# A change to a kernel

A Trainium2 kernel in raw Bass. Each change is traced through the code before it is run; then its result is given, and at the end why.

## The inputs

From the reference program:

~~~python
D_MODEL = 1024
BATCH = 1
SEQ = 128
DEPTH = 2
DEC_BATCH = 1
DEC_SEQ = 256
PAST_LEN = 128
GRID_W = 64
CONV_DIM = 256
CONV_WIDTH = 3
NA_HEADS = 4
NA_HEAD_DIM = 64
NA_DIM = NA_HEADS * NA_HEAD_DIM
NA_WIN_ROWS = 8
NA_WIN_COLS = 16
ML_HEADS = 4
ML_HEAD_DIM = 128
ML_DIM = ML_HEADS * ML_HEAD_DIM
ML_CHUNK = 64
N_DIRS = 2
N_GROUPS = 4
EXPERTS_PER_GROUP = 4
N_EXPERTS = N_GROUPS * EXPERTS_PER_GROUP
TOP_K = 2
EXPERT_FF = 512
ROPE_BASE = 10000.0
ATTN_BLOCK = 128
EPS = 1e-6
N_MOD = 6
SPLIT_POINTS = (CONV_DIM, 2 * CONV_DIM, 3 * CONV_DIM,
                3 * CONV_DIM + NA_DIM, 3 * CONV_DIM + 2 * NA_DIM, 3 * CONV_DIM + 3 * NA_DIM,
                3 * CONV_DIM + 3 * NA_DIM + ML_DIM, 3 * CONV_DIM + 3 * NA_DIM + 2 * ML_DIM,
                3 * CONV_DIM + 3 * NA_DIM + 3 * ML_DIM, 3 * CONV_DIM + 3 * NA_DIM + 4 * ML_DIM)
IN_COLS = 3 * CONV_DIM + 3 * NA_DIM + 4 * ML_DIM + 2 * N_DIRS * ML_HEADS
MIX_DIM = CONV_DIM + NA_DIM + ML_DIM
~~~

The reference program's inputs, by name, type and shape:

~~~text
x_prompt: float32 [1, 128, 1024]
x_sample: float32 [1, 256, 1024]
cache_k: float32 [1, 2, 128, 4, 64]
cache_v: float32 [1, 2, 128, 4, 64]
state_C: float32 [1, 2, 2, 4, 128, 128]
state_n: float32 [1, 2, 2, 4, 128]
state_m: float32 [1, 2, 2, 4]
c: float32 [1, 1024]
c_ctx: float32 [1024]
w_mod: float32 [2, 1024, 6144]
b_mod: float32 [2, 6144]
ln1_g: float32 [2, 1024]
w_in: float32 [2, 1024, 3600]
conv_w: float32 [2, 3, 256]
na_rpb: float32 [2, 4, 15, 31]
ml_gate_b: float32 [2, 2, 2, 4]
ml_norm_g: float32 [2, 512]
w_out: float32 [2, 1024, 1024]
ln2_g: float32 [2, 1024]
w_rg: float32 [2, 1024, 4]
b_rg: float32 [2, 4]
w_re: float32 [2, 1024, 16]
b_re: float32 [2, 16]
w_gate: float32 [2, 16, 1024, 512]
w_up: float32 [2, 16, 1024, 512]
w_down: float32 [2, 16, 512, 1024]
final_g: float32 [1024]
~~~

## The kernel

This version passes the check below. Parts that the changes do not touch are left out, as marked.

~~~python
from contextlib import ExitStack
import numpy as np
import concourse.bass as bass
from concourse import mybir
ALU = mybir.AluOpType
ACT = mybir.ActivationFunctionType
F32 = mybir.dt.float32
F32R = mybir.dt.float32r
I32 = mybir.dt.int32
AX = mybir.AxisListType
P = 128
BIG = 2.0 ** 100
# ... lines 13 to 19 left out
PAIRS = 8
OVERFLOW = 12
BANKS = 8
LAYERS = 2
RELBIAS_DIFFS = 7
C_IDENT, C_MEAN = 0, P
# ... lines 26 to 120 left out
class Banks:
# ... lines 122 to 124 left out
    def place(self, name, bank):
        assert name not in self.at
        self.at[name] = (bank, self.used[bank])
        self.used[bank] += 1
    def wait_free(self, pe, name):
        bank, n = self.at[name]
        if n > 0:
            pe.wait_ge(self.drained[bank], n)
    def wait_full(self, eng, name):
        bank, n = self.at[name]
        eng.wait_ge(self.full[bank], n + 1)
    def wait_drained(self, eng, name):
        bank, n = self.at[name]
        eng.wait_ge(self.drained[bank], n + 1)
# ... lines 139 to 142 left out
def place_products(bk, layer):
# ... lines 144 to 160 left out
    for kind, *args in mixing_steps(layer):
        if kind == "gate_parts":
            spread("gate_parts")
        elif kind == "gates":
            spread("gates", over=before_heads)
        elif kind == "by_token":
            spread(tuple(args), over=before_heads)
        elif kind == "by_feature":
            spread(("fm", *args), over=before_heads)
        elif kind == "mod":
            mod(*args)
        elif kind == "gate_columns":
            spread("rowsA", "rowsB", over=before_heads)
        elif kind == "old_keys":
            spread("old_keys", over=before_heads)
        elif kind == "turn":
            spread(("turn", *args), over=before_heads)
        elif kind == "context_scores":
            spread(("sp", 0), ("sp", 1), over=before_heads)
        elif kind == "scores":
            spread(*[("scores", 2 * args[0] + odd) for odd in range(2)], over=before_heads)
        elif kind == "context_turn":
            spread("pTc", over=before_heads)
        elif kind == "turn_probs":
            spread(*[("pT", 2 * args[0] + odd) for odd in range(2)], over=before_heads)
        elif kind == "context_values":
            bk.place(("o", 0), 6)
            bk.place(("o", 1), 7)
        elif kind == "decay":
# ... lines 190 to 195 left out
        elif kind == "read":
# ... lines 197 to 216 left out
    for j in range(PAIRS):
        bk.place(("G", j), 2)
        bk.place(("U", j), 3)
        if j == JOB_PAIR:
            bk.place(("job", "gu"), 1)
        bk.place(("selT", j), 0)
        if j == JOB_PAIR:
# ... lines 224 to 226 left out
        bk.place(("aT", j), 1)
        if j == JOB_PAIR:
            bk.place(("job", "aT"), 3)
# ... lines 230 to 233 left out
            for x in range(8 if part == 0 else 4):
                bk.place(("gB", part, x), 6 + x % 2)
        bk.place(("y", j, 0), 4)
        if j == PAIRS - 1:
# ... lines 238 to 249 stand in the diff
JOB_PAIR = 1
JOB_POSITION = 2 * JOB_PAIR
JOB_SIZE = 32
LOOP_AFTER = 2
LOOP_FULL = {name: n + 1 for n, name in enumerate(["lxg", "lgu", "lselT", "laT", "ly"] + [("lback", m) for m in BACK_ORDER])}
LOOP_ACT = {"lxg": 1, "silu": 2, "lselT": 3, "laT": 4, "ly": 5}
LOOP_DVE = {name: n + 1 for n, name in enumerate(["lgu"] + [("lback", m) for m in BACK_ORDER])}
LOOP_BANK = {"lxg": 0, "lgu": 2, "lselT": 1, "laT": 3, "ly": 6,
             **{("lback", m): (7, 0, 3, 1)[n % 4] for n, m in enumerate(BACK_ORDER)}}
DOWN_CHUNKS = [("D", 0, 0), ("D", 1, 0), ("D", 0, 1), ("D", 1, 1)]
PAIR_CHUNKS = [(which, s, upper) for which in "GU" for upper in range(2) for s in range(2)] + DOWN_CHUNKS
JOB_PAIR_CHUNKS = [(which, s, upper) for upper in range(2) for which in "GU" for s in range(2)] + DOWN_CHUNKS
LOOP_CHUNKS = [("G", 0), ("U", 0), ("G", 1), ("U", 1), ("D", 0), ("D", 1)]
STATIC = PAIRS * len(PAIR_CHUNKS)
ORDERED = JOB_PAIR * len(PAIR_CHUNKS)
BEFORE_LOOP = (LOOP_AFTER + 1) * len(PAIR_CHUNKS)
def chunk_at(n):
    j, i = divmod(n, len(PAIR_CHUNKS))
    return (j, i, *(JOB_PAIR_CHUNKS if j == JOB_PAIR else PAIR_CHUNKS)[i])
def number_of(j, *chunk):
    return j * len(PAIR_CHUNKS) + (JOB_PAIR_CHUNKS if j == JOB_PAIR else PAIR_CHUNKS).index(chunk)
# ... lines 271 to 278 left out
def interleaved(k, run):
    first = k // run * run * P + k % run
    return slice(first, first + (P - 1) * run + 1, run)
def stream_loads(layer):
    loads, mods_read = [], [0]
    def mod(which, c):
        if c % 4 == 3:
            loads.append((("mod", which, c), ("mod", which, c // 4)))
        else:
            mods_read[0] += 1
            loads.append((("mod", which, c), mods_read[0]))
# ... lines 290 to 292 left out
    for kind, *args in mixing_steps(layer):
        if kind == "mod":
            mod(*args)
        elif kind == "by_token" and args[1] == 0 and args[0] in ("mq", "mk", "mv", "mo"):
            loads.append((("in", args[0]), (args[0], 2)))
        elif kind == "by_feature" and args[0] in (6, 8, 0):
            loads.append((("in", {6: "hq", 8: "kv", 0: "bc"}[args[0]]),
# ... lines 300 to 302 left out
LAST_SUMMED, FIN_SUMMED = 3, 4
# ... lines 304 to 306 left out
SHARED_BY_LAYERS = ("hnorm_ready", "y_high_ready", "gate_slot_ready", "h2_high_ready", "wgp_ready", "fabs_ready", "fexp_ready", "rope_ready", "rowsin_ready",
# ... lines 308 to 313 left out
IN_COLUMN = {"bc": 0, "hq": 512, "kv": 1024, "mq": 1536, "mk": 2048, "mv": 2560, "mo": 3072}
class Layer:
    def __init__(self, sem, number, ring_loaded, chunk_loaded, shared):
        self.number = number
# ... lines 318 to 320 left out
        self.bk = Banks([s(f"full{b}") for b in range(BANKS)], [s(f"drained{b}") for b in range(BANKS)])
# ... lines 322 to 325 left out
        self.index = {name: i for i, (name, _) in enumerate(self.loads)}
# ... lines 327 to 336 left out
        self.y_high_ready = shared["y_high_ready"]
# ... lines 338 to 377 left out
    def wait_loaded(self, eng, name):
        i = self.index[name]
        eng.wait_ge(self.ring_loaded[i % RING], 16 * (self.ring_before[i % RING] + i // RING + 1))
    def buffer(self, name):
        return self.index[name] % RING
    def wait_load_read(self, eng, i):
        last = self.loads[i][1]
        if isinstance(last, int):
            eng.wait_ge(self.mod_read, last)
        else:
            self.bk.wait_full(eng, last)
    def wait_chunk_loaded(self, eng, n):
        slot = slot_of(n)
        before = self.number * sum(slot_of(i) == slot for i in range(STATIC))
        eng.wait_ge(self.chunk_loaded[slot], 16 * (before + sum(slot_of(i) == slot for i in range(n + 1))))
    def wait_chunk_read(self, eng, n):
        j, i, which, s, upper = chunk_at(n)
        if not upper:
            if j == JOB_PAIR:
                reads = {("G", 1): 1, ("U", 1): 2, ("G", 0): 4, ("U", 0): 4, ("D", 1): 5, ("D", 0): 6}[which, s]
            else:
                reads = 2 * "GUD".index(which) + s + 1
            eng.wait_ge(self.first_half_read, 6 * j + reads)
# ... lines 401 to 407 stand in the diff
        eng.wait_ge(self.loop_act, job * len(LOOP_ACT) + LOOP_ACT[name])
    def wait_loop_dve(self, eng, name, job):
        eng.wait_ge(self.loop_dve, job * len(LOOP_DVE) + LOOP_DVE[name])
    def wait_loop_chunk_read(self, eng, i, job):
        self.wait_loop_full(eng, "ly" if LOOP_CHUNKS[i][0] == "D" else "lgu", job)
    def wait_loop_chunk_loaded(self, eng, i, job):
        eng.wait_ge(self.loop_loaded[i], job * 16)
def build(nc, a, o):
    D, FF, NT, TILES, DEPTH = 1024, 512, 384, 3, 2
    KT = D // P
    IN_COLS = a["w_in"].shape[2]
    STREAMS = ((0, slice(0, P)), (1, slice(P, NT)))
    ISQ = 1.0 / float(np.sqrt(128.0))
    with ExitStack() as ctx:
        place = {}
        def sb(name, shape, dt=F32):
            place[name] = -(-nc.sbuf_base // 32) * 32
            return ctx.enter_context(nc.sbuf_tensor(name, shape, dt))
        def sem(name):
            return ctx.enter_context(nc.semaphore(name))
# ... lines 428 to 430 left out
        layers = [Layer(sem, n, ring_loaded, chunk_loaded, shared) for n in range(DEPTH)]
        xT = sb("xT", [P, KT, NT])
        hT = sb("hT", [P, KT, NT])
        mixT = sb("mixT", [P, KT, NT])
# ... lines 435 to 458 left out
        gate_parts = mixT[:, 1, :]
# ... lines 460 to 463 left out
        rows = mixT[0:64, 2:8, :]
# ... lines 465 to 477 left out
        mean = cst[:, C_MEAN:C_MEAN + P]
# ... lines 479 to 481 left out
        S = arena[:, 1024:2048].rearrange("p (b n) -> p b n", b=2)
# ... lines 483 to 493 left out
        aT = arena[:, 5728:6240]
# ... lines 495 to 508 left out
        squares = (mixT, zqk[:].rearrange("p t d -> p (t d)").rearrange("p (k n) -> p k n", k=KT))
# ... lines 510 to 516 left out
        h2_low = over("h2_low", "mixT", 0, [P, 3, 1024])
# ... lines 518 to 520 left out
        shift_split = over("shift_split", "mixT", 6 * NT, [P, 512])
        y_high = over("y_high", "hT", 0, [P, 1024])
        y_low = over("y_low", "hT", 1024, [P, 1024])
# ... lines 524 to 552 left out
        gate_slot = piece(1)
# ... lines 554 to 556 left out
        extra, upto, before, shift = (piece(16) for _ in range(4))
# ... lines 558 to 577 left out
        ps = [ctx.enter_context(nc.psum_tensor(f"ps{b}", [P, 512], F32)) for b in range(BANKS)]
# ... lines 579 to 586 left out
        fin_turned, fin_copied, fin_copied_upper, fin_stored = (
            sem(n) for n in ("fin_turned", "fin_copied", "fin_copied_upper", "fin_stored"))
# ... lines 589 to 596 left out
        def _(sp):
# ... lines 598 to 600 left out
            for ly in layers:
# ... lines 602 to 616 left out
                for i, (name, _) in enumerate(ly.loads):
# ... lines 618 to 623 left out
                    else:
                        c0 = IN_COLUMN[which[0]]
# ... lines 626 to 697 left out
        def _(pool):
            def small_loads(ly):
# ... lines 700 to 719 left out
                if not ly.first:
                    for slot in (9, 10):
                        layers[d - 1].wait_chunk_read(pool, max(n for n in range(STATIC) if slot_of(n) == slot))
# ... lines 723 to 735 left out
            pool.dma_start(relb[:], bias_windows[0]).then_inc(layers[0].relb_loaded, 16)
            for ly in layers:
# ... lines 738 to 771 left out
                if d + 1 < DEPTH:
                    pool.wait_ge(ly.jobs_ready, ly.number + 1)
                    small_loads(layers[d + 1])
                    pool.dma_start(relb[:], bias_windows[d + 1]).then_inc(layers[d + 1].relb_loaded, 16)
            for k in range(1, FIN_SUMMED + 1):
# ... lines 777 to 779 left out
                pool.tensor_tensor(mixT[:, 0, :], mixT[:, 0, :], mixT[:, k, :], ALU.add).then_inc(fin_summed, 1)
        @block.tensor
        def _(pe):
# ... lines 783 to 788 left out
            for ly in layers:
                bk = ly.bk
                def begin(name):
                    bk.wait_free(pe, name)
                    return ps[bk.bank(name)]
# ... lines 794 to 845 left out
                def by_token(what, t):
                    load = ("in", "kv" if what in ("kvp", "nv") else what)
                    c0, n = (256, 256) if what == "nv" else (0, 512)
# ... lines 849 to 1044 left out
                def route(k):
                    wait_gained(k)
                    lanes = slice(32 * (k % 4), 32 * (k % 4) + 32)
                    return pe.matmul(ps[bk.bank("lgT")][lanes, 0:NT], wroute[:, k, :], hT[:, k, :], start=(k < 4),
                                     stop=(k >= 4))
                def turn_gained(k):
                    wait_gained(k)
                    for t in range(TILES):
                        p = ps[bk.bank(("h2", 3 * (k // 4) + t))]
# ... lines 1054 to 1067 left out
                def sum_tokens(t):
                    for k in (0, KT - 1):
                        mm = pe.matmul(sums[:, t:t + 1], squares[1][:, k, t * P:(t + 1) * P], mean[:, 0:1],
# ... lines 1071 to 1092 left out
                def add_shift(upper):
                    for t in range(TILES):
                        i = 3 * upper + t
                        done(pe.matmul(ps[bk.bank(("h2", i))][:, :], std[:, t * P:(t + 1) * P],
# ... lines 1097 to 1129 left out
                def chunk(n):
                    ly.wait_chunk_loaded(pe, n)
                    kt = 2 if chunk_at(n)[2] == "D" else 4
                    return slots[slot_of(n)].rearrange("p (k n) -> p k n", k=kt)
                def scatter(j, m):
                    if m == 0:
                        bk.wait_drained(pe, ("y", j, 0))
# ... lines 1137 to 1142 stand in the diff
                              skip_group_check=with_job)
                    mm = pe.matmul(p[:, 0:NT], y_low[:, m * P:(m + 1) * P], selT[:], start=False, stop=not with_job,
                                   skip_group_check=with_job)
                    if not with_job:
                        done(mm, ("back", j, m))
                def scatter_job(half):
                    if half == 0:
                        bk.wait_drained(pe, ("job", "y"))
                    for part in (job_high, job_low):
                        for q in range(4):
                            m = 4 * half + q
                            lanes = slice(JOB_SIZE * q, JOB_SIZE * q + JOB_SIZE)
                            p = ps[bk.bank(("back", JOB_PAIR, m))]
# ... lines 1156 to 1158 left out
                            if part is job_low:
                                done(mm, ("back", JOB_PAIR, m))
                def job_gate_up(ks):
                    p = ps[bk.bank(("job", "gu"))]
                    if ks[0] == 0:
                        begin(("job", "gu"))
                    for k in ks:
                        w = [chunk(number_of(JOB_PAIR, which, 0, k // 4)) for which in "GU"]
# ... lines 1167 to 1184 left out
                def job_turn():
                    bk.wait_drained(pe, ("job", "gu"))
                    p = begin(("job", "aT"))
                    for r in range(2):
                        mm = pe.transpose(p[:, r * 64:(r + 1) * 64], job_act_in[:, r::2], ident[0:64, 0:64])
                    done(mm, ("job", "aT"))
                def job_down(fs):
                    p = ps[bk.bank(("job", "y"))]
                    if fs[0] == 0:
                        begin(("job", "y"))
                        bk.wait_drained(pe, ("job", "aT"))
                    first = JOB_PAIR * len(PAIR_CHUNKS)
# ... lines 1197 to 1206 left out
                def overflow_jobs(count):
                    for name in (("G", LOOP_AFTER), ("U", LOOP_AFTER), ("aT", LOOP_AFTER), ("selT", LOOP_AFTER)):
# ... lines 1209 to 1211 left out
                    with pe.Fori(1, count) as job:
# ... lines 1213 to 1216 left out
                        p = ps[LOOP_BANK["lxg"]]
# ... lines 1218 to 1220 left out
                        p = ps[LOOP_BANK["lgu"]]
# ... lines 1222 to 1228 left out
                        p = ps[LOOP_BANK["lselT"]]
# ... lines 1230 to 1233 left out
                        p = ps[LOOP_BANK["laT"]]
# ... lines 1235 to 1238 left out
                        p = ps[LOOP_BANK["ly"]]
                        for f in range(4):
                            if f % 2 == 0:
                                w = loop_chunk(4 + f // 2)
                            for s in range(2):
                                mm = pe.matmul(p[64 * s:64 * s + 64, :], aT[:, f * P:f * P + 64],
# ... lines 1245 to 1247 left out
                        for n, m in enumerate(BACK_ORDER):
                            if n >= 4:
                                ly.wait_loop_dve(pe, ("lback", BACK_ORDER[n - 4]), job)
                            rows_of = slice(64 * (m // 4), 64 * (m // 4) + 64)
                            pe.matmul(ps[LOOP_BANK["lback", m]][:, 0:NT].rearrange("p (b n) -> p b n", b=6),
# ... lines 1253 to 1256 left out
                for j in range(PAIRS):
# ... lines 1258 to 1262 left out
                    cols = [slice(at + 64 * s, at + 64 * s + 64) for s in range(2)]
                    pair_cols = slice(selected_at(j), selected_at(j) + P)
# ... lines 1265 to 1268 left out
                    for whiches, k in [(order, k) for order in (("GU",) if j == JOB_PAIR else ("G", "U")) for k in range(KT)]:
# ... lines 1270 to 1275 left out
                        for i in range(len(w)):
# ... lines 1277 to 1279 left out
                            if k == 3 and (j != JOB_PAIR or s == 1):
# ... lines 1281 to 1283 left out
                        if j == JOB_PAIR and k % 4 == 3:
                            job_gate_up(range(k - 3, k + 1))
                    def back(half):
                        for m in range(4 * half, 4 * half + 4) if j > 0 else ():
                            scatter(j - 1, m)
                        if j - 1 == JOB_PAIR:
# ... lines 1290 to 1302 left out
                    if j == JOB_PAIR:
# ... lines 1304 to 1306 left out
                    p = begin(("aT", j))
                    for f in range(4):
                        mm = pe.transpose(p[:, f * P:(f + 1) * P], act_in[:, interleaved(f, 2)], ident)
                    done(mm, ("aT", j))
                    if j == JOB_PAIR:
                        job_turn()
                    back(1)
                    if j in GATHER_AFTER:
# ... lines 1315 to 1318 left out
                        cols_of = slice(start, start + (384 + JOB_SIZE if part == 0 else 256))
                        for x in range(n):
                            p = begin(("gB", part, x))
                            done(gather(p, [sel_r[:, t, cols_of] for t in range(TILES)],
                                        [x] if part == 0 else [2 * x, 2 * x + 1]), ("gB", part, x))
                    bk.wait_drained(pe, ("aT", j))
# ... lines 1325 to 1334 stand in the diff
                    if j < PAIRS - 1:
                        for f in range(4):
                            for y in range(2):
                                down(f, y)
# ... lines 1339 to 1352 stand in the diff
                    else:
                        pe.wait_ge(fin_scaled_act, k // 2 + 1)
                    for t in range(TILES):
                        mm = pe.transpose(ps[2 * t + k // 4][:, (k % 4) * P:(k % 4 + 1) * P],
                                          fin_scaled_rows[:, k, t * P:(t + 1) * P], ident)
                    mm.then_inc(fin_turned, 1)
                for m in range(4, KT):
                    scatter(PAIRS - 1, m)
# ... lines 1361 to 1379 stand in the diff
            def link(ins):
                chain[0] += 1
                ins.then_inc(act_chain, 1)
                act.wait_ge(act_chain, chain[0])
            for first, n, src in (
# ... lines 1385 to 1400 left out
            for ly in layers:
                bk, L = ly.bk, ly.number
                def drain(name, ins):
                    ins.then_inc(bk.drained[bk.bank(name)], 1)
                def full_of(name):
                    bk.wait_full(act, name)
                    return ps[bk.bank(name)]
                def gain():
                    act.wait_ge(mod_ready, 2 * L + 2)
                    for k in range(KT):
                        bk.wait_drained(act, ("wo", k))
                        act.activation(squares[1][:, k, :], xT[:, k, :], ACT.Square).then_inc(ly.squares_ready, 1)
                        if k < KT - 1:
                            for j, cols in STREAMS:
                                ins = act.activation(hT[:, k, cols], xT[:, k, cols], ACT.Copy, scale=gains[:, L, 1, k, j:j + 1])
# ... lines 1416 to 1422 left out
                def norm(n):
                    for k in range(KT):
                        if n == 1:
                            bk.wait_drained(act, ("wo", k))
                        elif not ly.first:
                            layers[L - 1].bk.wait_drained(act, ("back", PAIRS - 1, k))
# ... lines 1429 to 1431 left out
                    act.wait_ge(mod_ready, 2 * L + n + 1)
                    for k in range(KT):
                        act.wait_ge(ly.scaled_ready, L * KT + k + 1)
                        for j, cols in STREAMS[:1 + (k in LATENT_ON_ACT)]:
                            act.activation(hT[:, k, cols], hT[:, k, cols], ACT.Identity,
                                           scale=gains[:, L, n, k, j:j + 1], bias=modT[:, L, 24 * n + k, j:j + 1]
# ... lines 1438 to 1445 left out
                def gates_end():
                    act.wait_ge(ly.rowsin_ready, ly.number + 1)
                    act.activation(rows[:, 4, P:NT], rows[:, 3, P:NT], ACT.Exp, bias=m0[:, :], scale=-1.0
# ... lines 1449 to 1451 left out
                    act.activation(rows[:, 5, :], rows[:, 2, :], ACT.Exp, scale=-1.0).then_inc(ly.rowsout_ready, 1)
                def by_token(what, t):
                    p = full_of((what, t))
                    if what == "kvp" and not ly.first:
                        act.wait_ge(layers[L - 1].kv_stored, 16 * 2)
                    if what == "mq":
                        ins = act.copy(zqk[:, t, 0:512], p[:, :])
                    elif what == "mk":
# ... lines 1460 to 1462 left out
                    elif what == "mv":
                        ins = act.copy(vaug[:, t, :, 0:P], p[:, :].rearrange("p (h d) -> p h d", h=4))
                    elif what == "mo":
                        ins = act.copy(sigo[:, t, :], p[:, :])
                    elif what == "kvp":
# ... lines 1468 to 1473 left out
                def by_feature(i):
# ... lines 1475 to 1481 left out
                    elif i < 6:
                        act.copy(upad[:, i - 4, 1:129], p[:, 0:P])
                        ins = act.copy(upad[:, i - 4, 130:386], p[:, P:NT])
                    elif i < 8:
# ... lines 1486 to 1516 left out
                def values(m):
                    if m % 2 == 1:
                        p = full_of(("o", m // 2))
                        drain(("o", m // 2), act.copy(mixT[:, 2 + m // 2, :], p[:, 0:NT]))
                def decay(i):
# ... lines 1522 to 1527 left out
                    for b in range(4):
                        ins = act.activation(W[:, i % 2, b * P:(b + 1) * P], p[:, b * P:(b + 1) * P], ACT.Exp,
                                             bias=tokg[:, tiles_of_s[b], lane:lane + 1], scale=-1.0)
# ... lines 1531 to 1533 left out
                    for t in (1, 2):
                        p = full_of(("int", h, t))
                        ins = act.activation(inter[:, i % 2, t, :], p[:, back * 129:(back + 1) * 129], ACT.Copy,
                                             scale=tokg[:, 5 + t, lane:lane + 1])
# ... lines 1538 to 1570 left out
                act.activation(head[:, 1, :], head[:, 0, :], ACT.Sqrt, bias=eps, scale=1.0 / P
                               ).then_inc(ly.hstd_ready, 1)
                for h in range(4):
                    p = full_of(("hT", h))
                    drain(("hT", h), act.copy(mixT[:, 4 + h, :], p[:, 0:NT]))
                gain()
                act.wait_ge(ly.rstd_ready, ly.number + 1)
                for i in range(6):
                    p = full_of(("h2", i))
                    act.activation(h2_high[:, i % 3, (i // 3) * 512:(i // 3 + 1) * 512], p[:, :], ACT.Copy,
                                   scale=token_rstd[:, i % 3:i % 3 + 1]).then_inc(ly.h2_high_ready, 1)
# ... lines 1582 to 1589 left out
                def overflow_jobs():
                    with act.Fori(1, count) as job:
                        def loop_full_of(name):
                            ly.wait_loop_full(act, name, job)
                            return ps[LOOP_BANK[name]]
# ... lines 1595 to 1601 left out
                        act.copy(aT, p[:, :]).then_inc(ly.loop_act, 1)
                        p = loop_full_of("ly")
                        act.copy(loop_y, p[:, :].rearrange("p (m n) -> p m n", m=4)).then_inc(ly.loop_act, 1)
                for j in range(PAIRS):
# ... lines 1606 to 1610 left out
                    if j == JOB_PAIR:
# ... lines 1612 to 1615 left out
                    p = full_of(("aT", j))
                    drain(("aT", j), act.copy(aT, p[:, :]))
                    if j == JOB_PAIR:
                        p = full_of(("job", "aT"))
                        drain(("job", "aT"), act.copy(job_aT, p[:, 0:P].rearrange("p (r n) -> p r n", r=2)))
# ... lines 1621 to 1625 left out
                    if j in GATHER_AFTER:
                        part = GATHER_AFTER.index(j)
                        for x in range(8 if part == 0 else 4):
                            p = full_of(("gB", part, x))
                            if part == 0:
                                ins = act.copy(xg[:, x, 0:384 + JOB_SIZE], p[:, 0:384 + JOB_SIZE])
                            else:
                                start = 256 * (part - 1)
                                ins = act.copy(xg[:, 2 * x:2 * x + 2, start:start + 256],
# ... lines 1635 to 1643 stand in the diff
                        p = full_of(("job", "y"))
                        act.activation(job_high[:], p[:, 0:256], ACT.Copy, scale=job_gate).then_inc(ly.job_act, 1)
            for k in range(KT):
                layers[-1].bk.wait_drained(act, ("back", PAIRS - 1, k))
                act.activation(mixT[:, k, :], xT[:, k, :], ACT.Square).then_inc(fin_sq, 1)
                if k % 2 == 0:
                    act.activation(fin_scaled_rows[:, k, :], xT[:, k, :], ACT.Copy,
                                   scale=vT[:, 0, V_FINAL + k:V_FINAL + k + 1]).then_inc(fin_scaled_act, 1)
            act.wait_ge(fin_sum, 1)
            act.activation(small[:, 40:43], ps[6][:, 0:3], ACT.Sqrt, bias=eps).then_inc(fin_root, 1)
            act.wait_ge(fin_root, 2)
            act.wait_ge(fin_turned, KT)
            for t in range(TILES):
                act.activation(fin_rows[:, t, 512:1024], ps[2 * t + 1][:, :], ACT.Copy, scale=small[:, 40 + t:41 + t]
                               ).then_inc(fin_copied_upper, 1)
        @block.vector
        def _(dve):
# ... lines 1661 to 1672 left out
            for k in range(KT):
                dve.wait_ge(x_turned, k + 1)
                dve.tensor_copy(xT[:, k, :], ps[k][:, 0:NT]).then_inc(x_copied, 1)
            for ly in layers:
                bk, L = ly.bk, ly.number
                def drain(name, ins):
                    ins.then_inc(bk.drained[bk.bank(name)], 1)
                def full_of(name):
                    bk.wait_full(dve, name)
                    return ps[bk.bank(name)]
# ... lines 1683 to 1702 left out
                def sum_square(n, k):
# ... lines 1704 to 1706 left out
                    if k > 1:
                        dve.wait_ge(ly.summed_ready, n * summed_early(L) + k - 1)
                    dve.tensor_tensor(squares[n][:, 0, :], squares[n][:, 0, :], squares[n][:, k, :], ALU.add
                                      ).then_inc(ly.summed_ready, 1)
                def scale(n, k):
                    dve.tensor_tensor(hT[:, k, :], xT[:, k, :], std[:], ALU.mult).then_inc(ly.scaled_ready, 1)
                def shift_latent(n, k):
                    cols = STREAMS[1][1]
                    if k not in LATENT_ON_ACT:
                        dve.wait_ge(ly.scaled_ready, L * KT + k + 1)
                        dve.tensor_scalar(hT[:, k, cols], hT[:, k, cols], gains[:, L, n, k, 1:2],
                                          modT[:, L, 24 * n + k, 1:2], ALU.mult, ALU.add).then_inc(ly.h_dve, 1)
                def norm(n):
                    bk.wait_drained(dve, ("ss", n))
                    link(dve.reciprocal(std[:], std[:]))
                    if n == 0 and ly.first:
                        for k in range(KT):
                            scale(n, k)
# ... lines 1725 to 1727 left out
                    dve.wait_ge(mod_ready, 2 * L + n + 1)
                    for k in range(KT + 1):
                        if k < KT and (n == 1 or not ly.first):
                            scale(n, k)
                        if k > 0:
                            shift_latent(n, k - 1)
                def gates():
# ... lines 1735 to 1742 left out
                    F, B = slice(0, 32), slice(32, 64)
                    segments = ((F, slice(0, P)), (F, slice(P, NT)), (B, slice(P - 1, None, -1)),
                                (B, slice(NT - 1, P - 1, -1)))
# ... lines 1746 to 1749 left out
                    for n, (r, c) in enumerate(segments):
# ... lines 1751 to 1753 left out
                    if not ly.first:
                        dve.wait_ge(layers[L - 1].stored, 16 * 4)
# ... lines 1756 to 1781 left out
                def by_feature(i):
# ... lines 1783 to 1790 left out
                    taps = [vT[:, L, V_CONV + 2 * w + c:V_CONV + 2 * w + c + 1] for w in range(3)]
                    out = ((mixT[:, c, 0:P], 1, P), (mixT[:, c, P:NT], 130, 256))
                    for dst, c0, n in out:
                        ins = dve.tensor_scalar(dst, upad[:, c, c0:c0 + n], taps[1], None, ALU.mult)
                    link(ins)
                    for w, shift in ((0, -1), (2, 1)):
                        for dst, c0, n in out:
                            ins = dve.scalar_tensor_tensor(dst, upad[:, c, c0 + shift:c0 + shift + n], taps[w],
# ... lines 1799 to 1801 left out
                    dve.tensor_tensor(mixT[:, c, :], mixT[:, c, :], cb[:, c, :], ALU.mult).then_inc(ly.conv_ready, 1)
# ... lines 1803 to 1826 left out
                def split_shift():
                    bk.wait_full(dve, "rowsA")
                    bk.wait_full(dve, "rowsB")
                    ways = ((0, slice(2 * P, NT)), (32, slice(P, 2 * P)))
# ... lines 1831 to 1892 left out
                if ly.first:
                    for d in range(DEPTH):
                        p = full_of(("vec", d))
                        n = V_ROWS if d == 0 else V_C
                        drain(("vec", d), dve.tensor_copy(vT[:, d, 0:n], p[:, 0:n]))
                    bk.wait_drained(dve, ("vec", 0))
# ... lines 1899 to 1905 stand in the diff
                dve.tensor_copy(wgp[:, :, 0:16], wgate[:]).then_inc(ly.wgp_ready, 1)
                dve.tensor_copy(caug[:, :, P], vT[:, L, V_N0:V_N0 + 8])
                for k in range(KT if ly.first else 0):
                    sum_square(0, k)
                norm(0)
# ... lines 1911 to 1913 left out
                for kind, *args in mixing_steps(ly.number):
# ... lines 1915 to 1929 left out
                    elif (kind, *args) == ("values", 1):
                        turn_probs(2)
                        turn_probs(3)
                    elif kind in steps and (kind, *args) != ("turn_probs", 3):
# ... lines 1934 to 1936 left out
                for h in range(4):
                    for t in range(TILES):
                        of_head = slice(h * P, (h + 1) * P)
# ... lines 1940 to 1943 left out
                def add_gated(gate0, m, p):
                    for j, cols in STREAMS:
                        ins = dve.scalar_tensor_tensor(xT[:, m, cols], p[:, cols], modT[:, L, gate0 + m, j:j + 1],
# ... lines 1947 to 1950 left out
                for j in range(2):
                    ins = dve.tensor_tensor(shift_route[:, j], wroute[:, :, 0:20], modT[:, L, 24:32, j, None].broadcast_to((P, KT, 20)),
# ... lines 1953 to 1967 left out
                dve.wait_ge(mod_ready, 2 * L + 2)
                for j, cols in STREAMS:
                    ins = dve.tensor_scalar(hT[:, KT - 1, cols], xT[:, KT - 1, cols], gains[:, L, 1, KT - 1, j:j + 1], None,
# ... lines 1971 to 2007 left out
                def h2_rest(tiles):
                    for i in tiles:
                        of_half = slice(i // 3 * 512, i // 3 * 512 + 512)
                        p = full_of(("h2", i))
                        dve.wait_ge(ly.h2_high_ready, 6 * ly.number + i + 1)
                        drain(("h2", i), dve.scalar_tensor_tensor(h2_low[:, i % 3, of_half], p[:, :],
                                                                  token_rstd[:, i % 3:i % 3 + 1],
                                                                  h2_high[:, i % 3, of_half].bitcast(F32), ALU.mult,
# ... lines 2016 to 2122 left out
                def overflow_jobs():
                    with dve.Fori(1, count) as job:
# ... lines 2125 to 2130 left out
                        def loop_full_of(name):
                            ly.wait_loop_full(dve, name, job)
                            return ps[LOOP_BANK[name]]
# ... lines 2134 to 2143 left out
                def scale_out(k):
                    bk.wait_drained(dve, ("back", PAIRS - 1, k))
                    dve.tensor_scalar(fin_scaled_rows[:, k, :], xT[:, k, :], vT[:, 0, V_FINAL + k:V_FINAL + k + 1],
                                      None, ALU.mult).then_inc(fin_scaled, 1)
                for j in range(PAIRS + 1):
# ... lines 2149 to 2152 left out
                    if j == PAIRS:
# ... lines 2154 to 2163 left out
                    if j == JOB_PAIR:
# ... lines 2165 to 2170 left out
                    for s in range(2):
                        half_rows = slice(64 * s, 64 * s + 64)
                        both = p[half_rows, NT:NT + 32].rearrange("p (b e) -> p b e", b=2)[:, :, 2 * j + s]
                        ins = dve.tensor_reduce(gate_slot[half_rows, :], both, AX.X, ALU.add)
# ... lines 2175 to 2178 left out
                    if j == JOB_PAIR:
                        p = full_of(("job", "selT"))
                        dve.wait_ge(ly.job_act, 3 * ly.number + 2)
                        both = p[:, NT:NT + 32].rearrange("p (b e) -> p b e", b=2)[:, :, JOB_POSITION]
                        drain(("job", "selT"), dve.tensor_reduce(job_gate, both, AX.X, ALU.add))
                    for m in range(KT if j > 0 else 0):
# ... lines 2185 to 2198 stand in the diff
                    if j == JOB_PAIR:
                        p = full_of(("job", "y"))
                        dve.wait_ge(ly.job_act, 3 * ly.number + 3)
                        drain(("job", "y"), dve.scalar_tensor_tensor(job_low[:], p[:, 0:256], job_gate,
                                                                     job_high[:].bitcast(F32), ALU.mult, ALU.subtract))
                for m in range(KT):
                    bk.wait_drained(dve, ("back", PAIRS - 1, m))
# ... lines 2206 to 2209 left out
            for t in range(TILES):
                dve.tensor_scalar(fin_rows[:, t, 0:512], ps[2 * t][:, :], small[:, 40 + t:41 + t], None, ALU.mult
# ... lines 2212 to 2231 left out
~~~

## The check

Each version is built for the chip and then run in the instruction-level simulator with its race detector on. The run must end, and the outputs must be finite and agree with the reference within bounds. A version can fail by a data race, a semaphore race, a deadlock, NaN or inf, wrong values, a read of memory that it has not written, or a refusal by the build. The simulator fills memory that was never written with NaN and refuses most reads of bytes that still belong to an earlier tile.

## Change 1, to the kernel above

~~~diff
--- before.py
+++ after.py
@@ -238,12 +238,19 @@
             for m in range(4):
                 bk.place(("back", j, m), LAST_BANKS[m])
         bk.place(("y", j, 1), 5)
+        if j == PAIRS - 1:
+            bk.place(("y", j, 2), 4)
         if j == JOB_PAIR:
             bk.place(("job", "y"), 7)
     for m in range(4, 8):
         bk.place(("back", PAIRS - 1, m), LAST_BANKS[m])
 GATHER_AFTER = (0, 3, 4)
 BACK_ORDER = (0, 4, 1, 5, 2, 6, 3, 7)
+HALVES = ((0, 512), (512, 1024))
+LAST_PIECES = ((0, 512), (512, 768), (768, 1024))
+OUT_PIECES = 2 * (PAIRS - 1) + len(LAST_PIECES)
+def pieces(j):
+    return LAST_PIECES if j == PAIRS - 1 else HALVES
 BACK_BANKS = (4, 5, 6, 7, 2, 3, 6, 1)
 GATHER_BACK_BANKS = (4, 5, 6, 7, 2, 3, 1, 5)
 LAST_BANKS = (6, 7, 1, 3, 6, 7, 6, 7)
@@ -401,7 +408,7 @@
         elif j == JOB_PAIR and s == 0:
             self.bk.wait_full(eng, ("job", "y" if which == "D" else "gu"))
         else:
-            self.bk.wait_full(eng, ("y", j, 1) if which == "D" else (which, j))
+            self.bk.wait_full(eng, ("y", j, len(pieces(j)) - 1) if which == "D" else (which, j))
     def wait_loop_full(self, eng, name, job):
         eng.wait_ge(self.loop_full, job * len(LOOP_FULL) + LOOP_FULL[name])
     def wait_loop_act(self, eng, name, job):
@@ -1137,6 +1144,8 @@
                         bk.wait_drained(pe, ("selT", j))
                     if m == 4:
                         bk.wait_drained(pe, ("y", j, 1))
+                    if (j, m) == (PAIRS - 1, 6):
+                        bk.wait_drained(pe, ("y", j, 2))
                     p = begin(("back", j, m))
                     with_job = j == JOB_PAIR
                     pe.matmul(p[:, 0:NT], y_high[:, m * P:(m + 1) * P], selT[:], start=True, stop=False,
@@ -1325,10 +1334,11 @@
                     out = [begin(("y", j, y)) for y in range(2)]
                     def down(f, y):
                         w = [chunk(first + 8 + f // 2 * 2 + s) for s in range(2)]
+                        c0, c1 = pieces(j)[y]
                         for s in range(2):
-                            mm = pe.matmul(out[y][64 * s:64 * s + 64, :], aT[:, f * P + 64 * s:f * P + 64 * s + 64],
-                                           w[s][:, f % 2, y * 512:(y + 1) * 512], start=(f == 0), stop=(f == 3))
-                            if f == 1 and y == 1 and (j != JOB_PAIR or s == 1):
+                            mm = pe.matmul(out[y][64 * s:64 * s + 64, 0:c1 - c0], aT[:, f * P + 64 * s:f * P + 64 * s + 64],
+                                           w[s][:, f % 2, c0:c1], start=(f == 0), stop=(f == 3))
+                            if f == 1 and y == len(pieces(j)) - 1 and (j != JOB_PAIR or s == 1):
                                 mm.then_inc(ly.first_half_read, 1)
                             if f == 3 and s == 1:
                                 done(mm, ("y", j, y))
@@ -1339,14 +1349,14 @@
                             if j == JOB_PAIR and f % 2 == 1:
                                 job_down((f - 1, f))
                     else:
-                        for f in range(4):
-                            down(f, 0)
-                        down(0, 1)
-                        down(1, 1)
+                        for y in range(2):
+                            for f in range(4):
+                                down(f, y)
                         for m in range(4):
                             scatter(j, m)
-                        down(2, 1)
-                        down(3, 1)
+                        out.append(begin(("y", j, 2)))
+                        for f in range(4):
+                            down(f, 2)
                 def turn_out(k):
                     if k % 2:
                         pe.wait_ge(fin_scaled, k // 2 + 1)
@@ -1361,19 +1371,18 @@
                     if ly.number == DEPTH - 1:
                         turn_out(m - 4)
             layers[-1].bk.wait_drained(pe, ("back", PAIRS - 1, 3))
-            for k in range(4, KT - 1):
-                turn_out(k)
-            layers[-1].bk.wait_drained(pe, ("back", PAIRS - 1, 6))
+            turn_out(4)
             for k in (*range(FIN_SUMMED + 1, KT - 1), 0, KT - 1):
+                if k > FIN_SUMMED:
+                    turn_out(k)
                 if k == 0:
                     pe.wait_ge(fin_summed, FIN_SUMMED)
                 else:
                     pe.wait_ge(fin_sq, k + 1)
                 for t in range(TILES):
-                    mm = pe.matmul(ps[6][:, t:t + 1], mixT[:, k, t * P:(t + 1) * P], mean[:, 0:1],
+                    mm = pe.matmul(ps[6][:, NT + t:NT + t + 1], mixT[:, k, t * P:(t + 1) * P], mean[:, 0:1],
                                    start=(k == FIN_SUMMED + 1 and t == 0), stop=(k == KT - 1), skip_group_check=True)
             mm.then_inc(fin_sum, 1)
-            turn_out(KT - 1)
         @block.scalar
         def _(act):
             chain = [0]
@@ -1635,9 +1644,9 @@
                                                p[:, :].rearrange("p (k n) -> p k n", k=2))
                             drain(("gB", part, x), ins)
                     act.wait_ge(ly.gate_slot_ready, 16 * ly.number + 2 * j + 2)
-                    for y in range(2):
+                    for y, (c0, c1) in enumerate(pieces(j)):
                         p = full_of(("y", j, y))
-                        act.activation(y_high[:, y * 512:(y + 1) * 512], p[:, :], ACT.Copy, scale=gate_slot
+                        act.activation(y_high[:, c0:c1], p[:, 0:c1 - c0], ACT.Copy, scale=gate_slot
                                        ).then_inc(ly.y_high_ready, 1)
                     if j == JOB_PAIR:
                         bk.wait_drained(act, ("job", "selT"))
@@ -1899,7 +1908,7 @@
                     bk.wait_drained(dve, ("vec", 1))
                     dve.sem_inc(vT_ready, 1)
                 if not ly.first:
-                    layers[L - 1].bk.wait_full(dve, ("y", PAIRS - 1, 1))
+                    layers[L - 1].bk.wait_full(dve, ("y", PAIRS - 1, 2))
                     dve.memset(upad[:], 0.0)
                     dve.memset(vaug[:, :, :, 128:129], 1.0).then_inc(pads_ready, 1)
                 dve.wait_ge(ly.gates_loaded, 16 * GATE_LOADS)
@@ -2185,14 +2194,13 @@
                         add_back(j - 1, m)
                     if j == 3:
                         select(sel_r[:, :, 256:512], 12, 4).then_inc(ly.sel_ready, 1)
-                    for y in range(2):
+                    for y, (c0, c1) in enumerate(pieces(j)):
                         p = full_of(("y", j, y))
-                        of_half = slice(y * 512, y * 512 + 512)
-                        dve.wait_ge(ly.y_high_ready, 16 * ly.number + 2 * j + y + 1)
-                        drain(("y", j, y), dve.scalar_tensor_tensor(y_low[:, of_half], p[:, :], gate_slot,
-                                                                    y_high[:, of_half].bitcast(F32), ALU.mult,
+                        dve.wait_ge(ly.y_high_ready, OUT_PIECES * ly.number + 2 * j + y + 1)
+                        drain(("y", j, y), dve.scalar_tensor_tensor(y_low[:, c0:c1], p[:, 0:c1 - c0], gate_slot,
+                                                                    y_high[:, c0:c1].bitcast(F32), ALU.mult,
                                                                     ALU.subtract))
-                        for m in range(4 if (j, y) == (PAIRS - 1, 0) else 0):
+                        for m in ((0, 1), (2, 3), ())[y] if j == PAIRS - 1 else ():
                             add_back(j, m)
                             if ly.number == DEPTH - 1 and m == 2:
                                 scale_out(1)
~~~

### Trace

1. The hunks, in order.
 - `place_products` adds ("y",7,2) on bank 4, after ("y",7,0) on bank 4 and ("y",7,1) on bank 5. `LAST_PIECES`, `pieces` and `OUT_PIECES` are new.
 - `wait_chunk_read` waits on the last piece of y.
 - `scatter` gains a wait for ("y",7,2) at m=6.
 - `down` takes its columns from `pieces`, and `first_half_read` moves to the last piece.
 - In the last pair, PE runs y0, y1, scatters 0..3, then y2.
 - The final PE section interleaves `turn_out(5..7)` with the sums, moves the sums to `ps[6]` columns 384..386, and drops the wait for ("back",7,6).
 - ACT writes `y_high` per piece, three times for pair 7.
 - The DVE pad memset waits for y2 full.
 - DVE writes `y_low` per piece, counts `y_high_ready` by 17 per layer, and runs add_backs 0,1 after y0 and 2,3 after y1.

2. Counts of `y_high_ready`. Pairs 0..6 give 2 each, so 14, and pair 7 gives 3, so `OUT_PIECES` = 17. Pair 0 of layer 0 waits for 1 and 2, and pair 3 for 7 and 8. Pair 7 waits for 15, 16 and 17. Layer 1, pair 0 waits for 18 and 19. ACT issues one increment per piece in the same order, so these agree.

3. Shapes. For y1, `c0, c1` = 512, 768, so the output is `[64, 0:256]` per s and the moving operand is `w[s][:, f % 2, 512:768]`. For y2 it is 768..1024, again 256 columns. Each output is at most 512 fp32 and stays in one bank. ACT and DVE read `p[:, 0:256]` and write the matching columns of `y_high` and `y_low`. Scatters 4 and 5 read columns 512..767 and 6 and 7 read 768..1023. The waits at m=4 and m=6 therefore cover the right pieces.

4. Do the accumulations disturb each other? y0 and y1 lie in banks 4 and 5. y2 starts with `start=(f == 0)` on bank 4, after `begin(("y", j, 2))` waits for the drain of y0. DVE issues that drain after `y_high_ready`, so ACT has also read y0. Each s writes its own 64 partitions, two whole quadrants, so the clearing by the first matmul stays within its half, as the Trainium skill's PSUM page describes the zero region. This closes.

5. Weight chunks. `mm.then_inc(ly.first_half_read, 1)` fires at f=1 of y2, twice for pair 7, raising the count to 6*7+5 and 6*7+6. Upper chunks are released at y2 full, after f=3. The old code also needed all four D chunks before it freed the first pair, since `down(0..3, 0)` preceded `down(1, 1)`. No new demand for slots arises.

6. Is there a cycle in the last pair? PE completes y0 and y1, and ACT and DVE drain y0. PE scatters 0..3 into banks 6, 7, 1, 3, which need earlier drains only. DVE runs add_back(7,0), add_back(7,1), drains y1, then add_back(7,2) and add_back(7,3). None of these needs y2. `scale_out(1)` waits on back 1, already added. PE begins y2 once y0 is drained, and DVE drains y2 afterwards. Scatter 6 needs y2 and back 4 drained, and DVE reaches both. No cycle is found.

7. Bank 4 has another user in the last layer: `turn_out`. It writes `ps[2 * t + k // 4]`, so for k=0 the banks are 0, 2 and 4, columns 0..127. Program order on PE is scatter(7,4), `turn_out(0)`, scatter(7,5), `turn_out(1)`, scatter(7,6). The wait for ("y",7,2) sits at scatter(7,6), after two turn_outs. Is y2 out of bank 4 when `turn_out(0)` writes there?
 - scatter(7,4) executes `bk.wait_drained(pe, ("y", j, 1))`, a count on bank 5. Its `begin` takes bank 6 and needs the drain of back(7,0). DVE issues both of those before the y2 drain.
 - `turn_out(0)` waits `fin_scaled_act` >= 1. ACT raises it after its y2 activation, then `wait_drained(("back", 7, 0))`, a Square, and the scaled copy. This orders ACT's own read of bank 4. It says nothing about DVE's read of y2.
 - DVE reads y2 with `scalar_tensor_tensor(y_low[:, c0:c1], p[:, 0:c1 - c0], ...)` after `y_high_ready` reaches 17*1+17 = 34. That same ACT increment lets DVE start while ACT continues towards `fin_scaled_act`.
 Nothing leads from the DVE read to the PE transpose. Both touch `ps[4]` columns 0..127 on all partitions.

8. Could another wait on the path carry it? `turn_out(1)` needs `fin_scaled` >= 1, raised by `scale_out(1)` after add_back(7,2), which precedes the y2 drain on DVE. That gives no cover either, and it writes bank 4 columns 128..255, also y2 data. The full semaphore for y2 orders PE before DVE, the opposite direction. In the old version bank 4 held only y0, whose drain scatter(7,0) awaited, so the reuse was covered there. Here it is open. The PSUM page of the Trainium skill also makes a PE write against a VectorE read in one bank and quadrant a collision.

9. The sums on `ps[6]`. The removed wait ordered add_back(7,6) before the first sum. Now `turn_out(5)` waits `fin_scaled` >= 3 and the k=5 sum waits `fin_sq` >= 6, which covers back(7,5). Separate columns would not avoid a conflict, since bank 6 is shared. If `scale_out(5)` follows add_back(7,6) on the DVE queue, `fin_scaled` covers it. That placement is in left-out lines, so this place remains undecided.

10. Removing the trailing `turn_out(KT - 1)` loses nothing: the loop calls it for k=5, 6 and 7, after `turn_out(4)`. All eight increments of `fin_turned` remain. `fin_sum` now also follows `turn_out(7)`, whose inputs do not depend on the root, so no cycle appears.

11. Layer crossing. PE passes scatter(7,6), and so the drain of y2, before layer 1 begins; bank 4 is safe there. The pad memset now waits for y2 full, which is PE's last use of `aT` and the D chunks.

12. The one fault shown entirely by printed lines is in layer 1: `turn_out(0)` and `turn_out(1)` write bank 4 with nothing ordering them after DVE's read of y2. A race detector would meet that missing order before any value comparison. The bank 6 sums are a weaker second candidate. The forecast is a data race on PSUM bank 4.

Verdict before the run: it fails with a data race (chance of passing: 6 in 100).

### Result

The version failed with a data race.

~~~text
PsumBankConflict: PSUM bank conflict (core 0): PE WRITE(ps4) and the earlier DVE READ(ps4) both use PSUM bank 4, partitions 0-31, and nothing orders them: the earlier instruction is DVE instruction #1108 and engine PE is only synchronized with DVE instructions through #1102.
Prior Instruction I-10227 : DVE TensorScalarPtr wait:S[y_high_ready]>=34 out=[dt.float32r@y_low_55_set+768:[[1024, 128], [1, 256]]] in=[dt.float32@ps4_set:[[512, 128], [1, 256]], dt.float32@route_set+198:[[320, 128], [1, 1]], dt.float32@y_high_54_set+768:[[1024, 128], [1, 256]]] op0=AluOpType.mult reverse0=False op1=AluOpType.subtract reverse1=False apply_transpose=False is_tensor_scalar_addr=False is_scalar_tensor_tensor=True is_tensor_tensor_scan=False negate_second_output=False  update:S[drained4_1]++1
Current Instruction I-6797 :  PE Matmult out=[dt.float32@ps4_set:[[512, 128], [1, 128]]] in=[dt.float32@cst_set:[[2459, 128], [1, 128]], dt.float32@zqk_set+256:[[3072, 128], [1, 128]]] start_tensor_calc=True stop_tensor_calc=True is_transpose=True tile_size=(128, 128) tile_position=(0, 0)  update:S[fin_turned]++1
~~~

## Trying a fix

Step 7 found this: the PE transpose updating fin_turned is turn_out(0), t=2; DVE #1108 is the y2 read at y_high_ready>=34, raising drained4_1, while PE knows DVE only through #1102. PE needs the ("y", 7, 2) drain there; scatter(7,4) can still precede it.

~~~diff
--- before.py
+++ after.py
@@ -1370,4 +1370,6 @@
                     scatter(PAIRS - 1, m)
                     if ly.number == DEPTH - 1:
+                        if m == 4:
+                            bk.wait_drained(pe, ("y", PAIRS - 1, 2))
                         turn_out(m - 4)
             layers[-1].bk.wait_drained(pe, ("back", PAIRS - 1, 3))
@@ -1376,4 +1378,6 @@
                 if k > FIN_SUMMED:
                     turn_out(k)
+                if k == FIN_SUMMED + 1:
+                    layers[-1].bk.wait_drained(pe, ("back", PAIRS - 1, 6))
                 if k == 0:
                     pe.wait_ge(fin_summed, FIN_SUMMED)
@@ -1660,5 +1664,5 @@
                                    scale=vT[:, 0, V_FINAL + k:V_FINAL + k + 1]).then_inc(fin_scaled_act, 1)
             act.wait_ge(fin_sum, 1)
-            act.activation(small[:, 40:43], ps[6][:, 0:3], ACT.Sqrt, bias=eps).then_inc(fin_root, 1)
+            act.activation(small[:, 40:43], ps[6][:, NT:NT + 3], ACT.Sqrt, bias=eps).then_inc(fin_root, 1)
             act.wait_ge(fin_root, 2)
             act.wait_ge(fin_turned, KT)
~~~

The bank 4 drain needs no later PE work, so no cycle appears. Two other places are mended: ACT's square root still read ps[6] columns 0..2, although the sums moved to 384..386, and the first sum shares bank 6 with add_back(7,6), so it now waits for that drain after turn_out(5). The remaining risk is a left-out line that still expects two pieces of y. A pass is more likely than not. Chance of passing: 83 in 100.

The patched version passed the check.

The run confirms that the three hunks together pass; none was tested alone, and the patched version was not run on a chip. The wait before `turn_out(0)` cures the bank 4 fault, giving up overlap of its transposes with DVE's y2 read. The square root's new columns follow from printed lines. The wait for ("back", 7, 6) rests on left-out lines, restores one the change dropped, and may be redundant.

## Why change 1 failed

The Trainium skill's PSUM page gives the rule: a PE write and a VectorE read in one bank and quadrant must be ordered. By that page an overlap on a chip raises `PSUM_COLLISION` and the reader mostly gets wrong data. Whether the two would overlap in time on a chip was not tested. Before the change bank 4 last held y0, whose drain `scatter` awaits at m=0.

The trace in hindsight. The forecast was right. Steps 7 and 8 decided it: bank 4, `turn_out(0)` and the value 34 hold, and `fin_scaled` gives no cover. Step 12's "The one fault shown entirely by printed lines" is false, since the printed lines show a second one. The change moved the sums to columns 384..386 of `ps[6]`, while ACT's printed square root still read columns 0..2; step 9 did not look at that reader, and the race stopped the run first. Step 9 also rested on left-out lines (where `scale_out(5)` and `add_back(7,6)` stand on DVE), and the results do not settle it. The patched version waits for ("back", 7, 6) before the sums, so it does not have that doubt. As for the deadlock question of step 6, the patched version ran to its end with the new order of the last pair.

To carry over. When a change puts a new tile in a PSUM bank, list every later writer of that bank, including those that address `ps[...]` directly, and check that each is ordered, by a wait or a chain of waits, after every other engine's accesses to the new tile in the quadrants that it writes. When a change moves a result to other columns, move every reader of it too.
